# A change to a kernel

A Trainium2 kernel in raw Bass. Each change is traced through the code before it is run; then its result is given, and at the end why.

## The inputs

From the reference program:

~~~python
D_MODEL = 2048
BATCH = 1
SEQ = 256
DEPTH = 2
CHUNK = 64
Q_BLOCK = 128
MLA_HEADS = 8
Q_LORA = 512
KV_LORA = 256
NOPE_DIM = 128
ROPE_DIM = 64
QK_HEAD = NOPE_DIM + ROPE_DIM
MLA_V_DIM = 128
MLA_WIDTH = MLA_HEADS * MLA_V_DIM
ROPE_BASE = 10000.0
GLA_HEADS = 4
GLA_DK = 128
GLA_DV = 256
GLA_K_WIDTH = GLA_HEADS * GLA_DK
GLA_WIDTH = GLA_HEADS * GLA_DV
GATE_RANK = 16
GATE_TAU = 16.0
MIX_WIDTH = MLA_WIDTH + GLA_WIDTH
IN_SPLITS = (Q_LORA, KV_LORA, ROPE_DIM, GLA_K_WIDTH, GLA_K_WIDTH, GLA_WIDTH, GATE_RANK, GLA_WIDTH)
IN_DIM = sum(IN_SPLITS)
D_FF = 5632
CONV_W = 3
NORM_EPS = 1e-6
kernel_name = "hybrid_mla_gla_convffn_trunk"
_drawn_inputs = setup_inputs
def setup_inputs(seed: int = 0) -> dict:
    key = jax.random.key(seed)
    ks = jax.random.split(key, 24)
    L = DEPTH
    def nrm(k, shape, fan_in):
        return jax.random.normal(k, shape, jnp.float32) * (fan_in ** -0.5)
    def gain(k, shape):
        return 1.0 + 0.02 * jax.random.normal(k, shape, jnp.float32)
    x = jax.random.normal(ks[0], (BATCH, SEQ, D_MODEL), jnp.float32)
    positions = jnp.broadcast_to(jnp.arange(SEQ, dtype=jnp.int32), (BATCH, SEQ))
    return {
        "x": x,
        "positions": positions,
        "attn_norm": gain(ks[1], (L, D_MODEL)),
        "w_in": nrm(ks[2], (L, D_MODEL, IN_DIM), D_MODEL),
        "cq_norm": gain(ks[3], (L, Q_LORA)),
        "w_uq": nrm(ks[4], (L, Q_LORA, MLA_HEADS * QK_HEAD), Q_LORA),
        "ckv_norm": gain(ks[5], (L, KV_LORA)),
        "w_ukv": nrm(ks[6], (L, KV_LORA, MLA_HEADS * (NOPE_DIM + MLA_V_DIM)), KV_LORA),
        "q_norm": gain(ks[7], (L, QK_HEAD)),
        "k_norm": gain(ks[8], (L, QK_HEAD)),
        "w_gate": nrm(ks[9], (L, GATE_RANK, GLA_K_WIDTH), GATE_RANK),
        "b_gate": 0.1 * jax.random.normal(ks[10], (L, GLA_K_WIDTH), jnp.float32),
        "gla_out_norm": gain(ks[11], (L, GLA_DV)),
        "mla_out_norm": gain(ks[12], (L, MLA_WIDTH)),
        "w_out": nrm(ks[13], (L, MIX_WIDTH, D_MODEL), MIX_WIDTH),
        "ffn_norm": gain(ks[14], (L, D_MODEL)),
        "w_up": nrm(ks[15], (L, D_MODEL, 2 * D_FF), D_MODEL),
        "conv_w": nrm(ks[16], (L, CONV_W, 2 * D_FF), CONV_W),
        "conv_b": 0.02 * jax.random.normal(ks[17], (L, 2 * D_FF), jnp.float32),
        "w_down": nrm(ks[18], (L, D_FF, D_MODEL), D_FF),
    }
def setup_inputs(seed=0):
    import zlib
    import numpy as np
    out = dict(_drawn_inputs(seed))
    spreads = {}
    factors = {'cq_norm': 4.569,
     'q_norm': 4.064,
     'k_norm': 4.696,
     'gla_out_norm': 5.676,
     'mla_out_norm': 3.046,
     'ffn_norm': 3.231,
     'conv_b': 3.091}
    for name, (base, spread) in spreads.items():
        noise = np.random.default_rng([zlib.crc32(name.encode()), seed]).standard_normal(out[name].shape)
        drawn = base * np.exp(spread * noise) if base else spread * noise
        out[name] = __import__('jax').numpy.asarray(drawn.astype(out[name].dtype))
    for name, factor in factors.items():
        out[name] = (out[name] * factor).astype(out[name].dtype)
    return out
~~~

## The kernel

This version passes the check below. Parts that the changes do not touch are left out, as marked.

~~~python
from contextlib import ExitStack
import numpy as np
import concourse.bass as bass
from concourse import mybir
F32 = mybir.dt.float32
F32R = mybir.dt.float32r
I32 = mybir.dt.int32
ACT = mybir.ActivationFunctionType
ALU = mybir.AluOpType
AX_X = mybir.AxisListType.X
P = 128
T = 256
TT = T // P
# ... lines 14 to 36 left out
K_TOK = [0, 6, 10]
K_MISC = 4
K_FEAT = K_TOK[2] + 4
# ... lines 40 to 50 left out
U_OUT = U_UQ + HEADS
U_FFN = U_OUT + 16
GROUP_UNITS = 12
UNITS = U_FFN + NG * GROUP_UNITS
PAIRS = UNITS // 2
assert DEPTH == 2
assert CHUNKS % SLOTS == 0 and UNITS % 2 == 0 and K_FFN % SLOTS == 0 and U_FFN % 2 == 0
FEAT_COLS = [C_GQ, C_GQ + 256, C_CQ, C_CQ + 256, C_CKV, C_G, C_G + 256, C_G + 512, C_G + 768]
Z_GQ, Z_CQ, Z_CKV, Z_G = 0, 4, 8, 10
H_FEAT, H_UKV, H_UQ, H_FFN = 0, 9, 13, 21
HALF_COPIES = H_FFN + NG * 4
MID_UNITS = 8 + NG * 4
ROW_LOADS = 11 + 3 * DEPTH
TWO_PI = 6.283185307179586
TURN_PARTS = (6.28125, 0.0019350051879882812, 3.01991598196686e-07)
NEARLY_PI = 3.1415925
ROUNDER = 12582912.0
ROPE_BASE = 10000.0
G_ATTN, G_FFN, G_CQ, G_CKV, G_MLA, G_GLA, G_QN, G_QR, G_KN, G_KR = 0, 16, 32, 36, 38, 46, 48, 49, 50, 51
# ... lines 70 to 77 stand in the diff
    def at(self, turn, count):
        return turn * self.n + count
def trunk_program(nc, t, out):
    with ExitStack() as ctx:
        def sb(name, shape, dt=F32):
            return ctx.enter_context(nc.sbuf_tensor(name, shape, dt))
        def semaphore(name):
            return ctx.enter_context(nc.semaphore(name))
        def signal(name, n):
            return Signal(semaphore(name), n)
        raw = sb("raw", [P, SLOTS, WORDS])
        hi = sb("hi", [P, SLOTS, WORDS], F32R)
        lo = sb("lo", [P, SLOTS, WORDS], F32R)
        xT = sb("xT", [P, KT, T])
        hx = sb("hx", [P, KT, 2 * T], F32R)
        mid = sb("mid", [P, 2 * GROUP, 2 * T], F32R)
        z = sb("z", [P, 18, T])
        zm = sb("zm", [P, T])
        qkn = sb("qkn", [P, 16, T])
        gv = sb("gv", [P, TT, GV_W])
        v = sb("v", [P, TT, HEADS * VD])
        half = sb("half", [P, 2, 2, T])
        sq = sb("sq", [P, 2, 2, T])
        gains = sb("gains", [P, GAINS])
        conv_p = sb("conv_p", [P, CONV + 1, 2, GROUP])
        params_all = sb("params_all", [P, DEPTH, PARAMS])
        cst = sb("cst", [P, CONSTS])
        cos = sb("cos", [P, T])
# ... lines 106 to 112 stand in the diff
        la = qkn[:, 12:16, :].rearrange("p a b -> p (a b)").rearrange("p (t c) -> p t c", t=TT)
        state = v[:, 0, :].rearrange("p (h e) -> p h e", h=GH)
        oT = qkn[:, 0:8, :].rearrange("p (e h) t -> p e (h t)", e=2)
        qn = gv[:, :, :].rearrange("p a b -> p (a b)").rearrange("p (h t) -> p h t", t=T)
        kn = qkn[:, 8:16, :]
        rope_tmp = rs[:, :].rearrange("p (a t) -> p a t", a=2)
        diag = z[:, 8:10, :].rearrange("p a b -> p (a b)").rearrange("p (c t) -> p c t", t=P)
        sq_sum = z[:, 10:12, :]
        a_sq = z[:, 14:16, :]
        a_sum = z[:, 16, :]
        wg = z[:, 16:18, :].rearrange("p a b -> p (a b)")
        qkr = z[:, 0:8, :]
        prob = half[:, :, :, :].rearrange("p a b t -> p a (b t)")
        probT = sq[:, :, :, :].rearrange("p a b t -> p a (b t)")
        vflat = v[:, :, :].rearrange("p a b -> p (a b)")
        yg = vflat[:, 0:512].rearrange("p (a t) -> p a t", a=2)
        yu = vflat[:, 512:1024].rearrange("p (a t) -> p a t", a=2)
        qkn_flat = qkn[:, :, :].rearrange("p a b -> p (a b)")
        ubuf = [x[:, 0:2 * (T + CONV - 1)].rearrange("p (a t) -> p a t", a=2) for x in (vflat[:, 1024:2048], qkn_flat)]
# ... lines 132 to 138 stand in the diff
        freq = cst[:, CO_FREQ:CO_FREQ + 1]
        eps = cst[:, CO_EPS:CO_EPS + 1]
        eps_q = cst[:, CO_EPSQ:CO_EPSQ + 1]
        decay = small[:, 0:16]
        top = small[:, 16:20]
        ntop = small[:, 20:24]
        sums = small[:, 24:28]
        rsum = small[:, 28:32]
        norms = small[:, 32:64]
        gain_qk = small[:, 64:65]
        x_scale_rows = small[:, 65:67]
        G = ctx.enter_context(nc.psum_tensor("G", [P, 4, 512], F32))
        X = ctx.enter_context(nc.psum_tensor("X", [P, 4, 512], F32))
        def h_slot(which, tile):
            return (tile + 8 * which) % KT
        def turn_of(j):
            return (j + 4) % 8
        def normed_at(j):
            order = [4, 5, 6, 0, 7, 1, 2, 3]
# ... lines 158 to 191 left out
        x_turned = semaphore("x_turned")
        x_copied = semaphore("x_copied")
# ... lines 194 to 199 left out
        in_squared = signal("in_squared", 8)
        in_square_used = signal("in_square_used", 6)
# ... lines 202 to 221 left out
        gate_soft = signal("gate_soft", 3)
        gate_log = signal("gate_log", 1)
# ... lines 224 to 302 left out
        def _(sp):
# ... lines 304 to 310 left out
            sp.dma_start(cst[:, :], t["consts"]).then_inc(const_landed, 16)
# ... lines 312 to 352 left out
            with sp.Fori(0, DEPTH) as l:
                L, r = bass.ds(l, 1), l * ROUNDS
                def tokens_block(j, first=0):
                    for q in range(first, 4):
                        c0 = C_GK + 512 * j
                        load(r, K_TOK[j] + q, (4, 512), w_in[L, :, 4 * q:4 * q + 4, c0:c0 + 512])
# ... lines 359 to 393 left out
        def _(pool):
            def sum_squares(squared, used, turn):
                for i in range(1, 7):
# ... lines 397 to 399 left out
                    pool.tensor_tensor(sq_sum, sq[:, 0, :, :] if i == 1 else sq_sum, sq[:, i % 2, :, :],
                                       ALU.add).then_inc(used.sem, 1)
            sum_squares(in_squared, in_square_used, 0)
            with pool.Fori(0, DEPTH) as l:
# ... lines 404 to 411 left out
                def o_round_off(h):
                    m = 8 + 2 * h
                    pool.wait_ge(o_high.sem, o_high.at(l, h + 1))
                    pool.tensor_tensor(hx[:, m:m + 2, T:2 * T], oT[:, :, h * T:(h + 1) * T],
                                       hx[:, m:m + 2, 0:T].bitcast(F32), ALU.subtract).then_inc(o_ready.sem, 1)
# ... lines 417 to 429 left out
                sum_squares(in_squared, in_square_used, l + 1)
        @block.scalar
        def _(act):
# ... lines 433 to 437 left out
            def split(r, k, l=None):
                n = WORDS
                if k in (K_MISC, K_MISC + 1):
                    n = 640
                    act.wait_ge(misc_landed[k - K_MISC].sem, misc_landed[k - K_MISC].at(l, 16))
                act.wait_ge(raw_landed[k % SLOTS], (r + k // SLOTS + 1) * 16)
                act.wait_ge(slot_free, r * SLOTS + k + 1)
                if K_UQ <= k < K_OUT:
                    for (_, part), (dst, _) in zip(head_parts(raw, k), head_parts(hi, k)):
                        ins = act.activation(dst, part, ACT.Copy)
                    ins.then_inc(hi_ready, 1)
                else:
                    act.activation(hi[:, k % SLOTS, 0:n], raw[:, k % SLOTS, 0:n], ACT.Copy).then_inc(hi_ready, 1)
# ... lines 451 to 453 left out
            def square_x(squared, used, turn, i):
                if i >= 2:
                    act.wait_ge(used.sem, used.at(turn, i - 1))
                act.activation(sq[:, i % 2, :, :], xT[:, 2 * i:2 * i + 2, :], ACT.Square).then_inc(squared.sem, 1)
            def norm_mean_root(l, which):
                act.wait_ge(norm_summed.sem, norm_summed.at(l, which + 1))
                act.activation(x_scale[:, :], X[:, which, 0:T], ACT.Sqrt, bias=eps, scale=1.0 / D).then_inc(norm_root.sem, 1)
                if which == 0:
                    act.activation(x_scale_rows, X[:, which, T:T + 2], ACT.Sqrt, bias=eps, scale=1.0 / D).then_inc(norm_root.sem, 1)
# ... lines 463 to 471 left out
            def up(l, g, par, r, k, ur, u):
                turn = l * NG + g
                for s in range(8):
                    split(r, k + s + 2)
# ... lines 476 to 478 left out
                    if s % 4 == 2:
                        act.wait_ge(conv_step.sem, conv_step.at(turn, 14 * f + 7))
                        act.activation(yg, yg, ACT.Silu).then_inc(gate_done.sem, 1)
                    if s == 5:
                        mid_round(l, g, par, 0)
                    if s % 2:
                        act.wait_ge(slot_free, r * SLOTS + (k + s + 1 + SLOTS))
                        act.wait_ge(unit_free, ur * 2 + u + s // 2 + 1)
                        copy_half(u + s // 2)
                if k == K_FFN:
                    mid_round(l, g, par, 1)
            def down(l, g, par, r, k, ur, u):
                for q in range(4):
                    split(r, k + q + 2)
                    if q == 1 and k + 4 < CHUNKS:
                        mid_round(l, g + 1, 1 - par, 1)
                    if k + 4 == CHUNKS:
                        for i in ((), (0, 1), (2, 3), (4, 5, 6, 7))[q]:
                            act.wait_ge(unit_free, ur * 2 + u + i + 3)
# ... lines 498 to 512 stand in the diff
                r = l * ROUNDS
                def copy_uq(j):
                    act.wait_ge(unit_done, l * MID_UNITS + 4 + j + 1)
                    copy_half(U_UQ + 2 * j)
                    split(r, K_UQ + j + 2)
                    act.wait_ge(slot_free, r * SLOTS + K_UQ + j + 1 + SLOTS)
                    copy_half(U_UQ + 2 * j + 1, 1)
                def copy_ukv(j):
                    for i in range(2):
                        act.wait_ge(unit_done, l * MID_UNITS + 2 * j + i + 1)
                        copy_half(U_UKV + 3 * j + i)
                        if i == 0:
                            split(r, K_UKV + j + 2)
                def o_square(h):
                    act.activation(sq[:, h % 2, :, :], oT[:, :, h * T:(h + 1) * T], ACT.Square).then_inc(o_squared.sem, 1)
                def o_mean_root(h):
                    act.wait_ge(o_summed.sem, o_summed.at(l, h + 1))
                    act.activation(rs[:, (h % 2) * T:(h % 2 + 1) * T], X[:, h, 0:T], ACT.Sqrt,
                                   bias=eps, scale=1.0 / GDV).then_inc(o_root.sem, 1)
                def o_round(h):
                    act.wait_ge(o_gated.sem, o_gated.at(l, h + 1))
                    act.activation(hx[:, 8 + 2 * h:10 + 2 * h, 0:T], oT[:, :, h * T:(h + 1) * T], ACT.Copy).then_inc(o_high.sem, 1)
                def qk_square(j):
                    u = U_UQ + 2 * j + 2 if j < 4 else U_UKV + (0, 1, 3, 4)[j - 4] + 1
                    act.wait_ge(unit_free, l * UNITS + u + 2)
                    if turn_of(j) >= 1:
                        act.wait_ge(qk_summed.sem, qk_summed.at(l, turn_of(j)))
                    heads = qn[:, 2 * j:2 * j + 2, :] if j < 4 else kn[:, 2 * j - 8:2 * j - 6, :]
                    act.activation(sq[:, 0, :, :], heads, ACT.Square).then_inc(qk_squared.sem, 1)
                    act.activation(sq[:, 1, 0, :], qkr[:, j, :], ACT.Square).then_inc(qk_squared.sem, 1)
                def qk_mean_root(j):
                    act.wait_ge(qk_summed.sem, qk_summed.at(l, turn_of(j) + 1))
                    act.activation(norms[:, 4 * j:4 * j + 4], X[:, j % 2, 0:4], ACT.Sqrt, bias=eps_q if j < 4 else eps,
                                   scale=1.0 if j < 4 else 1.0 / QK).then_inc(qk_root.sem, 1)
                for k in range(4):
                    split(r, k + 2, l)
                norm_mean_root(l, 0)
                for k in range(K_MISC, K_MISC + 2):
                    split(r, k + 2)
                act.wait_ge(slot_free, r * SLOTS + K_MISC + 2 + SLOTS)
                act.activation(rs[0:80, 0:T], X[0:80, 1, T:2 * T], ACT.Copy).then_inc(misc_half.sem, 1)
                for q in range(4):
# ... lines 555 to 565 stand in the diff
                act.wait_ge(gate_sums.sem, gate_sums.at(l, 1))
                act.activation(la, X[:, 2:4, :], ACT.Exp, scale=1.0 / TAU).then_inc(gate_decay.sem, 1)
                act.activation(decay, X[:, 1, 0:16], ACT.Exp, scale=1.0 / TAU).then_inc(gate_decay.sem, 1)
                for i in range(9):
                    split(r, K_FEAT + 2 * i + 2)
                    split(r, K_FEAT + 2 * i + 3)
                    act.wait_ge(slot_free, r * SLOTS + K_FEAT + 2 * i + 2 + SLOTS)
                    copy_half(U_FEAT + i)
                    if i == 0:
                        act.wait_ge(angle_small.sem, angle_small.at(l, 2))
                        act.activation(cos[:, :], rs[:, T:2 * T], ACT.Sin).then_inc(table_step.sem, 1)
                        act.activation(sin[:, :], sin[:, :], ACT.Sin).then_inc(table_step.sem, 1)
                    if 2 <= i <= 4:
                        act.wait_ge(z_scaled.sem, z_scaled.at(l, i + 1))
                        if i == 4:
                            act.wait_ge(c_square_used.sem, c_square_used.at(l, 1))
                        act.activation(sq[:, i % 2, :, :], z[:, 2 * i:2 * i + 2, :], ACT.Square).then_inc(c_squared.sem, 1)
                    if i == 5:
                        act.wait_ge(c_square_used.sem, c_square_used.at(l, 3))
                        act.wait_ge(misc_ready.sem, misc_ready.at(l, 1))
                        act.activation(rs[:, 0:T], X[:, 3, 0:T], ACT.Sqrt, bias=eps, scale=1.0 / Q_LORA).then_inc(c_root.sem, 1)
                        act.activation(rs[:, T:2 * T], X[:, 3, T:2 * T], ACT.Sqrt, bias=eps, scale=1.0 / KV_LORA).then_inc(c_root.sem, 1)
# ... lines 588 to 622 left out
                for j in range(4):
# ... lines 624 to 626 left out
                    split(r, K_OUT + j + 2)
                def exps(h):
                    act.wait_ge(tops_scaled.sem, tops_scaled.at(l, h + 1))
                    if h >= 2:
                        act.wait_ge(probs_turned.sem, probs_turned.at(l, h - 1))
                    for b in range(TT):
                        a0, a1 = (0, P) if b == 0 else (P, 3 * P)
                        at = 2 * (h % 2) + b
                        act.activation(prob[:, h % 2, a0:a1], X[:, h % 2, a0:a1], ACT.Exp,
                                       bias=ntop[:, at:at + 1], scale=norms[:, 2 * h + b:2 * h + b + 1],
                                       accum_out=sums[:, at:at + 1]).then_inc(exps_done.sem, 1)
                exps(0)
                split(r, K_OUT + 6)
                for h in range(HEADS):
                    if h + 1 < HEADS:
                        exps(h + 1)
                    act.wait_ge(probs_turned.sem, probs_turned.at(l, h + 1))
                    if h >= 2:
                        act.wait_ge(values_done.sem, values_done.at(l, h - 1))
                    act.activation(probT[:, h % 2, 0:3 * P], X[:, 2, 0:3 * P], ACT.Copy).then_inc(probs_copied.sem, 1)
                    if h in (1, 3, 5):
# ... lines 648 to 653 stand in the diff
                for i in range(4):
                    act.wait_ge(a_scaled.sem, a_scaled.at(l, 2 * i + 2))
                    act.activation(hx[:, 2 * i:2 * i + 2, 0:T], qn[:, 2 * i:2 * i + 2, :], ACT.Copy).then_inc(a_high.sem, 1)
                def x_pair(i):
                    act.wait_ge(unit_free, l * UNITS + U_OUT + 8 + i + 1 + 2)
                    square_x(ff_squared, ff_square_used, l, i)
                for i in range(8):
                    split(r, K_OUT + 8 + i + 2)
                    if i >= 1:
                        x_pair(i - 1)
                    if 1 <= i <= 4:
                        round_x(1, i - 1, gains[:, G_FFN:G_FFN + KT])
                act.wait_ge(slot_free, r * SLOTS + K_FFN + SLOTS)
                for i in range(4, 8):
                    if i == 7:
                        x_pair(7)
                    round_x(1, i, gains[:, G_FFN:G_FFN + KT])
                mlp_order(act, l, up, down)
            for n in range(OUT_BY_ACT):
# ... lines 673 to 675 left out
        def _(dve):
            def split(r, k):
                n = 640 if k in (K_MISC, K_MISC + 1) else WORDS
                s = k % SLOTS
                dve.wait_ge(hi_ready, r * SLOTS + k + 1)
                if K_UQ <= k < K_OUT:
                    for (_, part), (h, _), (dst, _) in zip(head_parts(raw, k), head_parts(hi, k), head_parts(lo, k)):
                        ins = dve.tensor_tensor(dst, part, h.bitcast(F32), ALU.subtract)
                    ins.then_inc(lo_ready, 1)
                else:
                    dve.tensor_tensor(lo[:, s, 0:n], raw[:, s, 0:n], hi[:, s, 0:n].bitcast(F32),
                                      ALU.subtract).then_inc(lo_ready, 1)
# ... lines 688 to 701 left out
            def round_off_x(turn, which, i, gain_at):
                dve.wait_ge(h_high.sem, h_high.at(turn, 16 * which + 2 * i + 2))
                for j in range(2):
                    tile = 2 * i + j
                    h = hx[:, h_slot(which, tile), :]
                    dve.scalar_tensor_tensor(h[:, T:2 * T], xT[:, tile, :], gain_at[:, tile:tile + 1],
                                             h[:, 0:T].bitcast(F32), ALU.mult, ALU.subtract).then_inc(h_ready.sem, 1)
# ... lines 709 to 715 left out
            def mid_round_off(l, g, par, f):
                m = GROUP * par + 2 * f
                dve.wait_ge(mid_high.sem, mid_high.at(l * NG + g, f + 1))
                dve.tensor_tensor(mid[:, m:m + 2, T:2 * T], yu, mid[:, m:m + 2, 0:T].bitcast(F32),
                                  ALU.subtract).then_inc(mid_ready.sem, 1)
            def up(l, g, par, r, k, ur, u):
# ... lines 722 to 726 left out
                for s in range(8):
                    split(r, k + s + 2)
# ... lines 729 to 764 left out
            def down(l, g, par, r, k, ur, u):
                for q in range(4):
                    if k + q + 2 <= CHUNKS:
                        split(r, k + q + 2)
                    if q == 0 and k + 4 < CHUNKS:
                        gated_product(l, g + 1, 1)
                    if q == 2 and k + 4 < CHUNKS:
                        mid_round_off(l, g + 1, 1 - par, 1)
                    for i in range(2):
                        if i == 0:
                            dve.wait_ge(unit_done, l * MID_UNITS + g * 4 + (8 + q + 1))
                        else:
                            dve.wait_ge(slot_free, r * SLOTS + (k + q + 1 + SLOTS))
                        add_to_x(l, u + 2 * q + i, g * 8 + (16 + 2 * q + i), 4 * q + 2 * i)
                    if k + q + 2 > CHUNKS:
                        split(r, k + q + 2)
                    if k + 4 == CHUNKS and q >= 1:
                        round_off_x(l + 1, 0, 2 * q - 2, gains[:, G_ATTN:G_ATTN + KT])
                        round_off_x(l + 1, 0, 2 * q - 1, gains[:, G_ATTN:G_ATTN + KT])
                if k + 4 == CHUNKS:
                    round_off_x(l + 1, 0, 6, gains[:, G_ATTN:G_ATTN + KT])
                    round_off_x(l + 1, 0, 7, gains[:, G_ATTN:G_ATTN + KT])
            dve.sem_inc(lo_ready, SLOTS)
# ... lines 788 to 804 stand in the diff
                r, ur = l * ROUNDS, l * PAIRS
                dve.wait_ge(h_ready.sem, h_ready.at(l, 16))
                dve.tensor_copy(gains[:, :], params_all[:, bass.ds(l, 1), 0:GAINS]
                                .rearrange("p o g -> p (o g)")).then_inc(params_set.sem, 1)
                dve.wait_ge(params_set.sem, params_set.at(l, 1))
# ... lines 810 to 815 stand in the diff
                    dst = gk if j == 0 else gv[:, :, 512 * (j - 1):512 * j]
                    for b in range(TT):
                        ins = dve.tensor_scalar(dst[:, b, :], bank2(U_TOK + j)[:, b, :], x_scale_rows[:, b:b + 1], None, ALU.mult)
                    ins.then_inc(unit_free, 1)
                def state_step(n):
                    dve.wait_ge(update_done.sem, update_done.at(l, n + 1))
                    if n >= 1:
                        dve.wait_ge(reads_done.sem, reads_done.at(l, n))
                        dve.wait_ge(state_ready.sem, state_ready.at(l, 4 * n))
                    for h in range(GH):
                        new = X[:, h // 2, (h % 2) * GDV:(h % 2 + 1) * GDV]
                        if n == 0:
                            dve.tensor_copy(state[:, h, :], new).then_inc(state_ready.sem, 1)
                        else:
                            dve.scalar_tensor_tensor(state[:, h, :], state[:, h, :], decay[:, 4 * h + n:4 * h + n + 1],
                                                     new, ALU.mult, ALU.add).then_inc(state_ready.sem, 1)
                def copy_reads(n):
                    dve.wait_ge(reads_done.sem, reads_done.at(l, n + 1))
                    o_chunk = oT.rearrange("p e (h t) -> p h e t", h=GH)[:, :, :, n * CHUNK:(n + 1) * CHUNK]
                    dve.tensor_scalar(o_chunk, X[:, 2, :].rearrange("p (h e t) -> p h e t", h=GH, e=2),
                                      GDK ** -0.5, None, ALU.mult).then_inc(reads_copied.sem, 1)
                def o_normed(h):
                    s = rs[:, (h % 2) * T:(h % 2 + 1) * T]
                    dve.wait_ge(o_root.sem, o_root.at(l, h + 1))
                    dve.reciprocal(s, s).then_inc(o_scale.sem, 1)
                    dve.wait_ge(o_scale.sem, o_scale.at(l, h + 1))
                    for e in range(2):
                        o = oT[:, e, h * T:(h + 1) * T]
                        dve.scalar_tensor_tensor(o, o, gain(G_GLA + e), s, ALU.mult, ALU.mult).then_inc(o_scaled.sem, 1)
                tokens_out(0)
                for s in range(2):
                    split(r, K_MISC + s + 2)
                dve.wait_ge(misc_half.sem, misc_half.at(l, 1))
                dve.tensor_tensor(zm[0:80, :], X[0:80, 1, 0:T], rs[0:80, 0:T], ALU.add).then_inc(misc_added.sem, 1)
                dve.wait_ge(misc_added.sem, misc_added.at(l, 1))
# ... lines 851 to 858 stand in the diff
                dve.wait_ge(angle_step.sem, angle_step.at(l, 1))
                dve.tensor_scalar(sin[:, :], rs[:, 0:T], freq, None, ALU.mult).then_inc(angle_step.sem, 1)
                dve.wait_ge(angle_step.sem, angle_step.at(l, 2))
                dve.tensor_scalar(rs[:, T:2 * T], sin[:, :], 1.0 / TWO_PI, ROUNDER, ALU.mult, ALU.add).then_inc(angle_step.sem, 1)
                dve.wait_ge(angle_step.sem, angle_step.at(l, 3))
                dve.tensor_scalar(rs[:, T:2 * T], rs[:, T:2 * T], ROUNDER, None, ALU.subtract).then_inc(angle_step.sem, 1)
                for i, part in enumerate(TURN_PARTS):
                    dve.wait_ge(angle_step.sem, angle_step.at(l, 4 + i))
                    dve.scalar_tensor_tensor(sin[:, :], rs[:, T:2 * T], -part, sin[:, :], ALU.mult, ALU.add).then_inc(angle_step.sem, 1)
                dve.wait_ge(angle_step.sem, angle_step.at(l, 7))
                dve.tensor_scalar(sin[:, :], sin[:, :], NEARLY_PI, -NEARLY_PI, ALU.min, ALU.max).then_inc(angle_small.sem, 1)
                tokens_out(2)
                dve.wait_ge(gate_decay.sem, gate_decay.at(l, 1))
                dve.tensor_tensor(gk, gk, la, ALU.mult).then_inc(keys_decayed.sem, 1)
                dve.wait_ge(table_step.sem, table_step.at(l, 1))
                dve.tensor_scalar(rs[:, T:2 * T], rs[:, 0:T], -1.0, TWO_PI / 4, ALU.mult, ALU.add).then_inc(angle_small.sem, 1)
                dve.wait_ge(gate_decay.sem, gate_decay.at(l, 2))
                for i in range(9):
                    split(r, K_FEAT + 2 * i + 2)
                    split(r, K_FEAT + 2 * i + 3)
# ... lines 879 to 894 left out
                    if i == 6:
                        for n in range(3):
                            dve.wait_ge(c_high.sem, c_high.at(l, n + 1))
                            dve.tensor_tensor(mid[:, 2 * n:2 * n + 2, T:2 * T], z[:, Z_CQ + 2 * n:Z_CQ + 2 * n + 2, :],
                                              mid[:, 2 * n:2 * n + 2, 0:T].bitcast(F32), ALU.subtract).then_inc(c_ready.sem, 1)
# ... lines 900 to 903 left out
                def uq_out(j):
                    dve.wait_ge(half_copied, l * HALF_COPIES + H_UQ + 2 * j + 1)
                    add_halves(U_UQ + 2 * j, qn[:, 2 * j:2 * j + 2, :])
                    split(r, K_UQ + j + 2)
                    dve.wait_ge(half_copied, l * HALF_COPIES + H_UQ + 2 * j + 2)
                    add_halves(U_UQ + 2 * j + 1, qkr[:, j:j + 1, :], 1)
                def ukv_out(j):
                    for i in range(2):
                        dve.wait_ge(half_copied, l * HALF_COPIES + H_UKV + 2 * j + i + 1)
                        add_halves(U_UKV + 3 * j + i, kn[:, 4 * j + 2 * i:4 * j + 2 * i + 2, :])
                        if i == 0:
                            split(r, K_UKV + j + 2)
# ... lines 916 to 978 left out
                split(r, K_OUT + 2)
# ... lines 980 to 984 left out
                split(r, K_OUT + 3)
# ... lines 986 to 989 left out
                split(r, K_OUT + 4)
# ... lines 991 to 994 left out
                split(r, K_OUT + 5)
# ... lines 996 to 1023 left out
                split(r, K_OUT + 6)
                for h in range(HEADS):
# ... lines 1026 to 1031 left out
                    if h in (1, 3, 5):
                        split(r, K_OUT + 7 + h // 2)
# ... lines 1034 to 1038 left out
                def a_round_off(i):
                    dve.wait_ge(a_high.sem, a_high.at(l, i + 1))
                    dve.tensor_tensor(hx[:, 2 * i:2 * i + 2, T:2 * T], qn[:, 2 * i:2 * i + 2, :],
                                      hx[:, 2 * i:2 * i + 2, 0:T].bitcast(F32), ALU.subtract).then_inc(a_ready.sem, 1)
# ... lines 1043 to 1049 left out
                for i in range(8):
                    if i < 7:
                        split(r, K_OUT + 8 + i + 2)
                    dve.wait_ge(slot_free, r * SLOTS + K_OUT + 8 + i + 1 + SLOTS)
                    add_to_x(l, U_OUT + 8 + i, 8 + i, 2 * i)
                    if i == 7:
                        split(r, K_OUT + 8 + i + 2)
# ... lines 1057 to 1069 left out
        def _(pe):
# ... lines 1071 to 1076 left out
            def norm_sums(l, which, squared, used, turn):
# ... lines 1078 to 1081 left out
                squares = [sq_sum[:, 0, :], sq_sum[:, 1, :], sq[:, 1, 0, :], sq[:, 1, 1, :]]
                for n, x in enumerate(squares):
                    mm = pe.matmul(X[:, which, 0:T], ones, x, start=n == 0, stop=n == 3)
                if which == 0:
                    for b in range(TT):
                        for n, x in enumerate(squares):
                            mm = pe.matmul(X[:, which, T + b:T + b + 1], x[:, b * P:(b + 1) * P], ones[:, 0:1],
# ... lines 1089 to 1127 left out
                        if i == 1:
                            mm.then_inc(unit_done, 1)
                    mm.then_inc(slot_free, 1)
            pe.sem_inc(slot_free, SLOTS)
            pe.wait_ge(const_landed, 16)
            pe.wait_ge(x_landed, 32)
            for s in range(8):
                for j in range(2):
                    for i in range(TT):
                        mm = pe.transpose(x_bank(s)[:, j * T + i * P:j * T + (i + 1) * P],
                                          xtok[i][:, (2 * s + j) * P:(2 * s + j + 1) * P], ident)
                mm.then_inc(x_turned, 1)
            pe.wait_ge(rows_landed, ROW_LOADS * 16)
            for l in range(DEPTH):
                pe.wait_ge(x_copied, l + 1)
                pe.transpose(X[:, l, 0:GAINS], rows[0:GAINS, l * P:(l + 1) * P], ident[0:GAINS, 0:GAINS])
                for j in range(CONV + 1):
                    at = (DEPTH + l * (CONV + 1) + j) * P
                    mm = pe.transpose(X[:, l, GAINS + j * FT2:GAINS + (j + 1) * FT2], rows[0:FT2, at:at + P],
# ... lines 1147 to 1153 stand in the diff
                    if j > 0:
                        bank_free(ur, U_TOK + j)
                    for q in range(4):
                        w_hi, w_lo = take(r, K_TOK[j] + q)
                        for a in range(4):
                            kt = 4 * q + a
                            if j == 0 and a % 2 == 0:
                                pe.wait_ge(h_ready.sem, h_ready.at(l, kt + 2))
                            for i in range(TT):
                                x_hi, x_lo = (hx[:, kt, b * T + i * P:b * T + (i + 1) * P] for b in range(2))
                                bank = bank2(U_TOK + j)[:, i, :]
                                pe.matmul(bank, x_hi, w_hi[:, 512 * a:512 * a + 512], start=kt == 0, stop=False)
                                pe.matmul(bank, x_lo, w_hi[:, 512 * a:512 * a + 512], start=False, stop=False)
                                mm = pe.matmul(bank, x_hi, w_lo[:, 512 * a:512 * a + 512], start=False, stop=kt == KT - 1)
                        mm.then_inc(slot_free, 1)
                def update(n):
                    if n >= 1:
                        pe.wait_ge(state_ready.sem, state_ready.at(l, 4 * n))
                    lanes, i = slice(64 * (n % 2), 64 * (n % 2) + 64), n // 2
# ... lines 1173 to 1186 left out
                def c_sum(i):
                    pe.wait_ge(c_squared.sem, c_squared.at(l, i + 1))
                    for j in range(2):
                        mm = pe.matmul(X[:, 3, 0:T] if i < 2 else X[:, 3, T:2 * T], ones, sq[:, i % 2, j, :],
                                       start=i != 1 and j == 0, stop=i != 0 and j == 1)
                    mm.then_inc(c_square_used.sem, 1)
                def o_sum(h):
                    pe.wait_ge(o_squared.sem, o_squared.at(l, h + 1))
                    for e in range(2):
                        mm = pe.matmul(X[:, h, 0:T], ones, sq[:, h % 2, e, :], start=e == 0, stop=e == 1)
                    mm.then_inc(o_summed.sem, 1)
                tokens_block(0)
                norm_sums(l, 0, in_squared, in_square_used, l)
# ... lines 1200 to 1214 left out
                pe.wait_ge(gate_log.sem, gate_log.at(l, 1))
                for i in range(TT):
                    pe.matmul(X[:, 2 + i, :], suf, la[:, i, :], start=True, stop=True)
                for h in range(GH):
                    for i in range(TT):
                        mm = pe.matmul(X[:, 1, 4 * h + 2 * i:4 * h + 2 * i + 2], la[:, i, h * GDK:(h + 1) * GDK], ind,
# ... lines 1221 to 1267 left out
                    un = U_UKV + 3 * j + 2
                    bank_free(ur, un)
                    for a in range(2):
                        wv_hi, wv_lo = (w[:, a * 1024:(a + 1) * 1024].rearrange("p (h c) -> p h c", h=4)[:, :, NOPE:]
                                        for w in (w_hi, w_lo))
                        for i in range(TT):
                            x_hi, x_lo = (mid[:, 4 + a, b * T + i * P:b * T + (i + 1) * P] for b in range(2))
                            bank = bank2(un)[:, i, :].rearrange("p (h c) -> p h c", h=4)
                            pe.matmul(bank, x_hi, wv_hi, start=a == 0, stop=False)
                            pe.matmul(bank, x_lo, wv_hi, start=False, stop=False)
                            mm = pe.matmul(bank, x_hi, wv_lo, start=False, stop=a == 1)
                    mm.then_inc(slot_free, 1)
                def qk_sum(j):
                    n = turn_of(j)
                    pe.wait_ge(qk_squared.sem, qk_squared.at(l, 2 * n + 2))
                    if n == 0:
                        pe.wait_ge(o_root.sem, o_root.at(l, 4))
                    elif 2 <= n < 6:
                        pe.wait_ge(qk_normed.sem, qk_normed.at(l, normed_at(n + 2)))
                    elif n >= 6:
# ... lines 1288 to 1297 stand in the diff
                    pe.matmul(X[:, j % 2, :], ones, diag.rearrange("p c t -> p (c t)"), start=True,
                              stop=True).then_inc(k_scale_spread.sem, 1)
                def exchange(j):
                    pe.wait_ge(qk_normed.sem, qk_normed.at(l, normed_at(j)))
                    if turn_of(j) >= 2:
                        pe.wait_ge(rope_parts.sem, rope_parts.at(l, 2 * turn_of(j) - 2))
                    pe.matmul(X[:, 2 + j % 2, 0:T], rot, qkr[:, j, :], start=True, stop=True).then_inc(rope_turned.sem, 1)
                def out_g(i, tiles=(0, 1)):
                    bank_free(ur, U_OUT + i)
                    pair_chunk(r, K_OUT + i, U_OUT + i, 8, True, True, tiles=tiles)
                pe.wait_ge(c_ready.sem, c_ready.at(l, 3))
                ukv(0)
                ukv(1)
                qk_sum(4)
                uq(0)
                qk_sum(5)
                spread(4)
                uq(1)
                qk_sum(6)
# ... lines 1317 to 1340 left out
                def scores(h):
# ... lines 1342 to 1348 left out
                    for b in range(TT):
                        where = X[:, h % 2, 0:P] if b == 0 else X[:, h % 2, P:3 * P]
                        qs, ks = slice(b * P, (b + 1) * P), slice(0, (b + 1) * P)
                        pe.matmul(where, qn[:, h, qs], kn[:, h, ks], start=True, stop=False)
                        mm = pe.matmul(where, qkr[lanes, h // 2, qs], qkr[lanes, 4 + h // 2, ks], start=False, stop=True)
# ... lines 1354 to 1378 left out
                pe.matmul(X[:, 0, 0:T], ones, a_sum, start=True, stop=False)
                pe.wait_ge(a_squared.sem, a_squared.at(l, HEADS))
                pe.matmul(X[:, 0, 0:T], ones, a_sq[:, 1, :], start=False, stop=True).then_inc(a_summed.sem, 1)
                out_g(7, (1,))
                for i in range(8):
                    bank_free(ur, U_OUT + 8 + i)
                    pair_chunk(r, K_OUT + 8 + i, U_OUT + 8 + i, 0, True, True, a_ready if i == 0 else None, a_ready.at(l, 0))
                mlp_order(pe, l, up, down)
                pe.wait_ge(unit_free, l * UNITS + UNITS - 3 + 2)
            for n in range(8):
                pe.wait_ge(unit_free, UNITS * DEPTH + (2 if n >= 6 else 0))
                if 4 <= n < 6:
                    pe.wait_ge(out_copied[0], n - 3)
                for i in range(4):
                    mm = pe.transpose(out_bank(n)[:, i * P:(i + 1) * P],
                                      xT[:, 4 * (n // 2) + i, (n % 2) * P:(n % 2 + 1) * P], ident)
                mm.then_inc(out_turned, 1)
def shape_constants():
    c = np.zeros((P, CONSTS), np.float32)
# ... lines 1398 to 1405 stand in the diff
            c[m + ROPE // 2, CO_ROT + m] = -1
        else:
            c[m - ROPE // 2, CO_ROT + m] = 1
    for i in range(2):
        c[64 * i:64 * i + 64, CO_IND + i] = 1
    c[:, CO_FREQ] = (ROPE_BASE ** (-(at % (ROPE // 2)) * 2.0 / ROPE)).astype(np.float32)
    c[:, CO_EPS] = EPS
    c[:, CO_EPSQ] = EPS * QK
    return c
def kernel(**inputs):
    import concourse.bacc as bacc
    from concourse.bass_utils import run_bass_kernel_spmd
    nc = bacc.Bacc("TRN2", target_bir_lowering=False, num_devices=1)
    arrays, aps = {}, {}
    for name, a in [*inputs.items(), ("consts", shape_constants())]:
        a = np.ascontiguousarray(a)
        arrays[f"in_{name}"] = a
        aps[name] = nc.dram_tensor(f"in_{name}", a.shape, mybir.dt.from_np(a.dtype), kind="ExternalInput").ap()
    out = nc.dram_tensor("out_0", (1, T, D), F32, kind="ExternalOutput").ap()
# ... lines 1425 to 1427 left out
~~~

## The check

Each version is built for the chip and then run in the instruction-level simulator with its race detector on. The run must end, and the outputs must be finite and agree with the reference within bounds. A version can fail by a data race, a semaphore race, a deadlock, NaN or inf, wrong values, a read of memory that it has not written, or a refusal by the build. The simulator fills memory that was never written with NaN and refuses most reads of bytes that still belong to an earlier tile.

## Change 1, to the kernel above

~~~diff
--- before.py
+++ after.py
@@ -70,8 +70,8 @@
 GAINS = 52
 FT2 = 2 * FT
 PARAMS = GAINS + (CONV + 1) * FT2
-CO_ID, CO_ONES, CO_SEL, CO_SUF, CO_ROT, CO_IND, CO_FREQ, CO_EPS, CO_EPSQ = 0, 128, 256, 512, 640, 768, 770, 771, 772
-CONSTS = 773
+CO_ID, CO_ONES, CO_SUF, CO_ROT, CO_IND, CO_FREQ, CO_EPS, CO_EPSQ = 0, P, 2 * P, 3 * P, 4 * P, 4 * P + 2, 4 * P + 3, 4 * P + 4
+CONSTS = 4 * P + 5
 class Signal:
     def __init__(self, sem, n):
         self.sem, self.n = sem, n
@@ -106,7 +106,7 @@
         sin = sb("sin", [P, T])
         x_scale = sb("x_scale", [P, T])
         rs = sb("rs", [P, 2 * T])
-        small = sb("small", [P, 67])
+        small = sb("small", [P, 68])
         xtok = [z[:, 0:8, :].rearrange("p a b -> p (a b)"), qkn[:, 0:8, :].rearrange("p a b -> p (a b)")]
         rows = gv[:, :, :].rearrange("p a b -> p (a b)")
         gk = qkn[:, 8:12, :].rearrange("p a b -> p (a b)").rearrange("p (t c) -> p t c", t=TT)
@@ -132,7 +132,6 @@
         conv_all = params_all[:, :, GAINS:PARAMS].rearrange("p l (j s f) -> p l j s f", j=CONV + 1, s=2)
         ident = cst[:, CO_ID:CO_ID + P]
         ones = cst[:, CO_ONES:CO_ONES + P]
-        sel = [cst[:, CO_SEL + i * P:CO_SEL + (i + 1) * P] for i in range(2)]
         suf = cst[:, CO_SUF:CO_SUF + P]
         rot = cst[:, CO_ROT:CO_ROT + P]
         ind = cst[:, CO_IND:CO_IND + 2]
@@ -498,15 +497,17 @@
                             square_x(in_squared, in_square_used, l + 1, i)
                             round_x(0, i, gains[:, G_ATTN:G_ATTN + KT])
             split(0, 0)
-            for i in range(4):
+            for i in range(3):
                 act.wait_ge(x_copied, i + 1)
                 square_x(in_squared, in_square_used, 0, i)
-            act.wait_ge(x_copied, 8)
             act.wait_ge(rows_copied, DEPTH)
             for i in range(8):
+                act.wait_ge(x_copied, i + 1)
                 round_x(0, i, params_all[:, DEPTH - 1, G_ATTN:G_ATTN + KT])
                 if i == 1:
+                    square_x(in_squared, in_square_used, 0, 3)
                     split(0, 1)
+                    act.wait_ge(x_copied, 5)
                 if i % 2:
                     square_x(in_squared, in_square_used, 0, 4 + i // 2)
             with act.Fori(0, DEPTH) as l:
@@ -555,11 +556,13 @@
                     split(r, K_TOK[1] + q + 2)
                 act.wait_ge(gate_logits.sem, gate_logits.at(l, 1))
                 act.activation(la, X[:, 2:4, :], ACT.Abs).then_inc(gate_soft.sem, 1)
+                split(r, K_TOK[2] + 2)
                 act.wait_ge(gate_soft.sem, gate_soft.at(l, 1))
                 act.activation(la, la, ACT.Exp, scale=-1.0).then_inc(gate_soft.sem, 1)
+                split(r, K_TOK[2] + 3)
                 act.wait_ge(gate_soft.sem, gate_soft.at(l, 2))
                 act.activation(la, la, ACT.Ln, bias=ones[:, 0:1]).then_inc(gate_soft.sem, 1)
-                for q in range(4):
+                for q in range(2, 4):
                     split(r, K_TOK[2] + q + 2)
                 act.wait_ge(angle_small.sem, angle_small.at(l, 1))
                 act.activation(rs[:, 0:T], sin[:, :], ACT.Abs).then_inc(table_step.sem, 1)
@@ -648,6 +651,7 @@
                         split(r, K_OUT + 7 + h // 2)
                     if h >= 1:
                         a_square(l, h - 1)
+                act.activation(small[:, 67:68], eps, ACT.Sqrt)
                 a_square(l, HEADS - 1)
                 act.wait_ge(a_summed.sem, a_summed.at(l, 1))
                 act.activation(rs[:, 0:T], X[:, 0, 0:T], ACT.Sqrt, bias=eps, scale=1.0 / (HEADS * VD)).then_inc(a_root.sem, 1)
@@ -788,17 +792,23 @@
             dve.sem_inc(unit_free, 2)
             dve.memset(zm[64:96, :], 1.0).then_inc(zeroed, 1)
             dve.wait_ge(zeroed, 1)
-            for s in range(8):
+            def x_out(s):
                 dve.wait_ge(x_turned, s + 1)
                 dve.tensor_copy(xT[:, 2 * s:2 * s + 2, :], x_bank(s).rearrange("p (a t) -> p a t", a=2)).then_inc(x_copied, 1)
-                if s == 3:
-                    split(0, 0)
+            for s in range(4):
+                x_out(s)
+            split(0, 0)
             for l in range(DEPTH):
                 dve.wait_ge(rows_turned, l + 1)
                 dve.tensor_copy(params_all[:, l, :], X[:, l, 0:PARAMS]).then_inc(rows_copied, 1)
+            x_out(4)
+            x_out(5)
             dve.wait_ge(rows_copied, DEPTH)
             for i in range(8):
                 round_off_x(0, 0, i, params_all[:, DEPTH - 1, G_ATTN:G_ATTN + KT])
+                if i == 0:
+                    x_out(6)
+                    x_out(7)
                 if i == 1:
                     split(0, 1)
             with dve.Fori(0, DEPTH) as l:
@@ -810,6 +820,9 @@
                 def tokens_out(j):
                     for q in range(4):
                         split(r, K_TOK[j] + q + 2)
+                        if j == 2 and q == 1:
+                            dve.wait_ge(gate_soft.sem, gate_soft.at(l, 3))
+                            dve.scalar_tensor_tensor(la, X[:, 2:4, :], 0.0, la, ALU.min, ALU.subtract).then_inc(gate_log.sem, 1)
                     dve.wait_ge(slot_free, r * SLOTS + K_TOK[j] + 4 + SLOTS)
                     if j == 0:
                         norm_scale_x(l, 0)
@@ -851,8 +864,6 @@
                 dve.tensor_tensor(zm[0:80, :], zm[0:80, :], x_scale[0:80, :], ALU.mult).then_inc(misc_ready.sem, 1)
                 dve.tensor_tensor(gain_qk, gain(G_QN), gain(G_KN), ALU.mult).then_inc(gains_joined.sem, 1)
                 tokens_out(1)
-                dve.wait_ge(gate_soft.sem, gate_soft.at(l, 3))
-                dve.scalar_tensor_tensor(la, X[:, 2:4, :], 0.0, la, ALU.min, ALU.subtract).then_inc(gate_log.sem, 1)
                 dve.wait_ge(positions_landed.sem, positions_landed.at(l, 16))
                 dve.wait_ge(misc_ready.sem, misc_ready.at(l, 1))
                 dve.tensor_copy(rs[:, 0:T], cos[:, :].bitcast(I32)).then_inc(angle_step.sem, 1)
@@ -1147,7 +1158,7 @@
                                       ident[0:FT2, 0:FT2])
                 mm.then_inc(rows_turned, 1)
             pe.wait_ge(rows_copied, DEPTH)
-            pe.wait_ge(x_copied, 8)
+            pe.wait_ge(x_copied, 6)
             with pe.Fori(0, DEPTH) as l:
                 r, ur = l * ROUNDS, l * PAIRS
                 def tokens_block(j):
@@ -1288,10 +1299,10 @@
                         pe.wait_ge(qk_root.sem, qk_root.at(l, n - 1))
                     for b in range(TT):
                         tokens = slice(b * P, (b + 1) * P)
+                        pe.matmul(X[:, j % 2, b:b + 3:2], sq[:, 1, 0, tokens], ind, start=True, stop=False)
                         for i in range(2):
-                            where = X[:, j % 2, 2 * i + b:2 * i + b + 1]
-                            pe.matmul(where, sq[:, 1, 0, tokens], sel[i][:, 0:1], start=True, stop=False)
-                            mm = pe.matmul(where, sq[:, 0, i, tokens], ones[:, 0:1], start=False, stop=True)
+                            mm = pe.matmul(X[:, j % 2, 2 * i + b:2 * i + b + 1], sq[:, 0, i, tokens], ones[:, 0:1],
+                                           start=False, stop=True)
                     mm.then_inc(qk_summed.sem, 1)
                 def spread(j):
                     pe.wait_ge(diag_ready.sem, diag_ready.at(l, j - 3))
@@ -1398,8 +1409,6 @@
     at = np.arange(P)
     c[:, CO_ID:CO_ID + P] = np.eye(P)
     c[:, CO_ONES:CO_ONES + P] = 1
-    for i in range(2):
-        c[64 * i:64 * i + 64, CO_SEL + i * P:CO_SEL + (i + 1) * P] = 1
     c[:, CO_SUF:CO_SUF + P] = (at[:, None] > at[None, :]) & (at[:, None] // CHUNK == at[None, :] // CHUNK)
     for m in range(P):
         if m % ROPE < ROPE // 2:
~~~

### Trace

1. Hunks in the diff's order.
 - Constants: `CO_SEL` is dropped, the columns of `cst` behind it move, and `CONSTS` becomes 517.
 - `small` grows from 67 to 68 columns. The list `sel` goes.
 - Scalar prologue: squares 0 to 2 come first, `wait_ge(x_copied, 8)` goes, a wait `i + 1` enters the round loop, and square 3 and a wait for 5 enter at `i == 1`.
 - Scalar gate block: splits of chunks 12 and 13 move between Abs, Exp and Ln on `la`.
 - A new Sqrt writes `small[:, 67:68]`.
 - Vector prologue: `x_out(4..7)` move behind the `params_all` copies. The `gate_log` instruction moves into `tokens_out(2)`.
 - Tensor: the wait for `x_copied` falls from 8 to 6, and `qk_sum` uses `ind` with a strided output.
 - `shape_constants` loses the `sel` fill.

2. Constants. With P = 128: ID 0, ONES 128, SUF 256, ROT 384, IND 512 to 513, FREQ 514, EPS 515, EPSQ 516. The width is 517 with no overlap. The fill writes each surviving name, and `IND + i` marks rows 64i to 64i+63, as `sel[i]` did. `sel` has no printed user left.

3. `small[:, 67:68]`: does anything else own it? `x_scale_rows` is columns 65 to 66, so column 67 is new. The added Sqrt reads `eps`, which `norm_mean_root` already used as a bias on this engine. Nothing printed reads column 67. It closes.

4. `qk_sum`. For b = 0, `b:b + 3:2` is columns 0 and 2; for b = 1 it is columns 1 and 3. The output is [128, 2], the stationary operand is sq[:, 1, 0, tokens], and the moving operand is `ind`, [128, 2].
 Does the second `start=True` spoil columns 0 and 2? The Trainium skill's PSUM page says such a matmul clears the bank's bits and not its data, and that a strided output sets bits only on the columns it addresses. At b = 1 the sums in columns 0 and 2 are already complete. Within each b the two later matmuls go to columns b and 2 + b, whose bits the first has set, so on the chip they add. There column 2i + b gets the rope half of head i plus its NOPE squares, as before.

5. Vector prologue. The order is now x_out(0..3), split(0, 0), two `params_all` copies, x_out(4), x_out(5), `wait_ge(rows_copied, DEPTH)`, round_off_x(0), x_out(6), x_out(7), round_off_x(1), split(0, 1), round_off_x(2) and onward.
 Can it lock? x_out(5) needs `x_turned` 6. The tensor engine issues all eight groups of transposes before the rows, so it needs nothing later. round_off_x(0) needs `h_high` 2, that is the scalar round 0, which needs `x_copied` 1 and `rows_copied` 2. Both come earlier. No cycle here.

6. Tensor wait of 6. The first token block starts once `x_copied` is 6 and `h_ready` is 2. `x_bank` and `bank2` are in lines left out, so whether its banks exclude x_bank(6) and x_bank(7) cannot be settled from the printed code. By the end of that block `h_ready` has reached 16, which follows x_out(7) on the vector queue.

7. Scalar prologue, run by hand. `square_x(..., i)` reads xT tiles 2i and 2i+1, which x_out(i) writes while raising `x_copied` to i + 1. So square i needs `x_copied` at least i + 1.
 - Squares 0, 1, 2: waits 1, 2, 3. Covered.
 - `act.wait_ge(rows_copied, DEPTH)`: 2.
 - i = 0: wait 1, round tiles 0 and 1.
 - i = 1: wait 2, round tiles 2 and 3, then square 3, which needs 4. The largest explicit wait so far is 3.

8. Is square 3 unordered? `rows_copied` at 2 comes from vector instructions queued after x_out(3). The Trainium skill gives VectorE as a strict FIFO whose next operation normally waits for the pipe to empty, but warns that this drain is no fence for a same-engine read. Here the consumer is another engine behind a completion increment. Those copies also follow the rest of the chain: `rows_turned` comes after all the turns. `tokens_out` likewise signals only its last instruction for earlier writes. Square 3 is taken as ordered.

9. Continuing at i = 1: split(0, 1), then `act.wait_ge(x_copied, 5)`, then square 4. It reads tiles 8 and 9 and needs 5. Covered.
 - i = 2: wait 3, round tiles 4 and 5.
 - i = 3: wait 4, round tiles 6 and 7, then `square_x(..., 4 + 3 // 2)`, square 5. It reads xT[:, 10:12], which x_out(5) writes, so it needs 6. The largest value waited for is 5.

10. Does another chain order square 5 behind x_out(5)? Inside `square_x` the wait is `used.at(0, 4)`, raised by Pool's fourth addition. That addition reads squares the scalar engine made (0 to 4), so it leads back to `x_copied` 5 and no further. The `rows_copied` copies precede x_out(4) on the vector queue, so they say nothing about x_out(5). split(0, 1) waits for `raw_landed[1]`, an initial load, and `slot_free` at 2, which `pe.sem_inc(slot_free, SLOTS)` supplies at the start. The body of `round_x` is left out. Its visible job is to produce `h_high` from `xT` and a gain, and the diff itself adds the `x_copied` wait in front of its call.

 So the vector write of xT[:, 10:12] and the scalar Square reading the same bytes have no printed edge. The removed `act.wait_ge(x_copied, 8)` was that edge.

11. The rest of the loop.
 - i = 4: wait 5, round tiles 8 and 9.
 - i = 5: wait 6, round tiles 10 and 11, then square 6 on tiles 12 and 13, which needs 7. Short by one again. x_out(6) stands behind round_off_x(0), and nothing visible returns from it to the scalar engine.
 - i = 6: wait 7.
 - i = 7: wait 8, square 7 needs 8. Covered.
 Two reads, squares 5 and 6, are therefore short by one each.

12. Would the timing hide it? x_out(5) usually follows x_out(4) at once, while the scalar engine first runs square 4 and two rounds. The values may well come out right, yet the accesses stay unordered, which a race detector reports without needing a wrong value.

13. Gate block. Scalar: Abs, split 12, Exp, split 13, Ln, splits 14 and 15. Vector: split 12, split 13, wait `gate_soft` 3, `gate_log`, splits 14 and 15. Vector's split 13 needs the scalar split 13, which precedes Ln, and Ln needs nothing from `gate_log`. The position of the tensor's `gate_log` wait relative to the third token block is partly in lines left out, so a lock there is neither shown nor excluded. `la` keeps its chain of `gate_soft` 1, 2, 3.

14. Weighing. Constants, `small` and the vector order close. The prologue reads of xT[:, 10:12] and xT[:, 12:14] lack their `x_copied` waits on every schedule, and they come at the start of the run, ahead of the loop. The forecast is a data race on `xT` between the vector copy and the scalar Square, square 5 first.

Verdict before the run: it fails with a data race (chance of passing: 7 in 100).

### Result

The version failed with a data race.

~~~text
RaceCondition: Single-core race (core 0)
READ(xT) without proper synchronization with prior op WRITE(xT) which is DVE instruction #10, but this READ is only synchronized with DVE instructions through #9.
Prior Instruction I-2358 : DVE TensorCopy wait:S[x_turned]>=6 out=[dt.float32@xT_set+2560:[[4096, 128], [1, 512]]] in=[dt.float32@G_set+512:[[2048, 128], [1, 512]]]  update:S[x_copied]++1
Current Instruction I-1081 : ACT Activation wait:S[in_square_used]>=4 out=[dt.float32@sq_set+512:[[1024, 128], [1, 512]]] in=[dt.float32@xT_set+2560:[[4096, 128], [1, 512]], 0, 1, 0] func=ActivationFunctionType.Square  update:S[in_squared]++1
~~~

## Why change 1 failed

Another version passed the same check. Against the failing version:

~~~diff
--- before.py
+++ after.py
@@ -70,8 +70,8 @@
 GAINS = 52
 FT2 = 2 * FT
 PARAMS = GAINS + (CONV + 1) * FT2
-CO_ID, CO_ONES, CO_SUF, CO_ROT, CO_IND, CO_FREQ, CO_EPS, CO_EPSQ = 0, P, 2 * P, 3 * P, 4 * P, 4 * P + 2, 4 * P + 3, 4 * P + 4
-CONSTS = 4 * P + 5
+CO_ID, CO_ONES, CO_SUF, CO_ROT, CO_IND, CO_FREQ, CO_EPS, CO_EPSQ, CO_ONE_HOT = 0, P, 2 * P, 3 * P, 4 * P, 4 * P + 2, 4 * P + 3, 4 * P + 4, 4 * P + 5
+CONSTS = 4 * P + 8
 class Signal:
     def __init__(self, sem, n):
         self.sem, self.n = sem, n
@@ -132,6 +132,7 @@
         conv_all = params_all[:, :, GAINS:PARAMS].rearrange("p l (j s f) -> p l j s f", j=CONV + 1, s=2)
         ident = cst[:, CO_ID:CO_ID + P]
         ones = cst[:, CO_ONES:CO_ONES + P]
+        to_column = [cst[:, CO_ONE_HOT + 1 - i:CO_ONE_HOT + 3 - i] for i in range(2)]
         suf = cst[:, CO_SUF:CO_SUF + P]
         rot = cst[:, CO_ROT:CO_ROT + P]
         ind = cst[:, CO_IND:CO_IND + 2]
@@ -507,8 +508,8 @@
                 if i == 1:
                     square_x(in_squared, in_square_used, 0, 3)
                     split(0, 1)
-                    act.wait_ge(x_copied, 5)
                 if i % 2:
+                    act.wait_ge(x_copied, 5 + i // 2)
                     square_x(in_squared, in_square_used, 0, 4 + i // 2)
             with act.Fori(0, DEPTH) as l:
                 r = l * ROUNDS
@@ -1299,10 +1300,10 @@
                         pe.wait_ge(qk_root.sem, qk_root.at(l, n - 1))
                     for b in range(TT):
                         tokens = slice(b * P, (b + 1) * P)
-                        pe.matmul(X[:, j % 2, b:b + 3:2], sq[:, 1, 0, tokens], ind, start=True, stop=False)
+                        where = X[:, j % 2, b:b + 3:2]
+                        pe.matmul(where, sq[:, 1, 0, tokens], ind, start=True, stop=False)
                         for i in range(2):
-                            mm = pe.matmul(X[:, j % 2, 2 * i + b:2 * i + b + 1], sq[:, 0, i, tokens], ones[:, 0:1],
-                                           start=False, stop=True)
+                            mm = pe.matmul(where, sq[:, 0, i, tokens], to_column[i], start=False, stop=i == 1)
                     mm.then_inc(qk_summed.sem, 1)
                 def spread(j):
                     pe.wait_ge(diag_ready.sem, diag_ready.at(l, j - 3))
@@ -1409,6 +1410,7 @@
     at = np.arange(P)
     c[:, CO_ID:CO_ID + P] = np.eye(P)
     c[:, CO_ONES:CO_ONES + P] = 1
+    c[:, CO_ONE_HOT + 1] = 1
     c[:, CO_SUF:CO_SUF + P] = (at[:, None] > at[None, :]) & (at[:, None] // CHUNK == at[None, :] // CHUNK)
     for m in range(P):
         if m % ROPE < ROPE // 2:
~~~

The message reports square 5: `xT_set+2560` is 2560 / 256 = tile 10, and the read covers 512 elements, tiles 10 and 11. The writer is `x_out(5)`, which waits for `x_turned` 6 and raises `x_copied` to 6.

On the scalar engine, the first `i % 2` trip waits for 5 and runs square 4. Trip i = 2 waits for 3. Trip i = 3 waits for 4 and then issues `square_x(..., 4 + i // 2)`, square 5. Its own wait, `in_square_used>=4`, follows Pool additions that use squares 0 to 4 only. The highest `x_copied` awaited is therefore 5, set by `x_out(4)`, likely the message's #9, while `x_out(5)` is #10. The deleted `act.wait_ge(x_copied, 8)` had covered this read.

The repair waits for `5 + i // 2` before each such square: 5, 6, 7, 8 at i = 1, 3, 5, 7. That equals what squares 4 to 7 need, so it is a cure.

The rule comes from the message: a read must be synchronized with the prior write. On a chip this is a real hazard. The Trainium skill's architecture page says that the engines are parallel and meet only through semaphores, so the scalar engine could square stale `xT`. How often it would lose that race is not run.

The trace in hindsight. The forecast was right. Steps 9 and 10 decided it: square 5 needs 6, the largest wait is 5, and `used.at(0, 4)` leads only to square 4; the message prints that same `in_square_used>=4`. Step 11's second race, square 6 needing 7 after a wait for 6, is not run; the passing version waits for 7 there. Step 10 rested partly on `round_x`, steps 6 and 13 on left-out lines. The other version keeps the tensor wait of 6, the gate order and square 3 behind `rows_copied`, and passes, which clears those doubts for the simulator. Step 4 stays open: the failing version's form of `qk_sum`, which the message does not blame, was replaced, and no printed run settles it.

To carry over. When one wait for a whole buffer is split into per-piece waits, write beside each read the count that its own piece needs, on every trip, and compare it with the highest count already awaited on that engine.
